# A change to a kernel

A Trainium2 kernel in raw Bass. Each change is traced through the code before it is run; then its result is given, and at the end why.

## The inputs

From the reference program:

~~~python
D_MODEL = 1024
BATCH = 1
SEQ = 256
DEPTH = 1
HEAD_DIM = 64
D_MIX = D_MODEL
MOBA_HEADS = (D_MIX // 2) // HEAD_DIM
NSA_HEADS = (D_MIX // 2) // HEAD_DIM
NSA_KV_GROUPS = 2
MOBA_BLOCK = 256
MOBA_TOPK = 3
MOBA_QCHUNK = 32
NSA_CMP_LEN = 32
NSA_CMP_STRIDE = 16
NSA_CMP_HIDDEN = 256
NSA_SLC_BLOCK = 64
NSA_SLC_TOPN = 16
NSA_WINDOW = 512
NSA_QCHUNK = 64
NSA_N_GATES = 3
REL_BUCKETS = 32
REL_MAX_EXACT = REL_BUCKETS // 2
REL_MAX_DIST = 128
N_BIAS_HEADS = MOBA_HEADS + NSA_HEADS
D_FF = 2816
RMS_EPS = 1e-6
PROJ_SIZES = (MOBA_HEADS * HEAD_DIM,) * 3 + (NSA_HEADS * HEAD_DIM,) + (NSA_KV_GROUPS * HEAD_DIM,) * 6 + (NSA_HEADS * NSA_N_GATES,)
D_IN_PROJ = sum(PROJ_SIZES)
PROJ_SPLITS = tuple(int(s) for s in np.cumsum(PROJ_SIZES)[:-1])
MIX_WIDTH = D_MODEL
PLE_DIM = 256
DA_WIDTH = MIX_WIDTH // 2
DA_HEADS = 4
DA_V_DIM = DA_WIDTH // DA_HEADS
DA_HEAD_DIM = DA_V_DIM // 2
ROT_DIM = DA_HEAD_DIM // 4
ROPE_THETA = 500000.0
Q_BLOCK = 128
HG_HEADS = 4
CHUNK = 64
def setup_inputs(seed=0):
    out = dict(first_inputs(seed))
    for name, value in second_inputs(seed + 1).items():
        if name != "x":
            out[name + "_2"] = value
    return out
def setup_inputs(seed=0):
    import zlib
    import numpy as np
    out = dict(_drawn_inputs(seed))
    spreads = {}
    factors = {'cmp_pos_k': 3.38,
     'lam_q1_2': 6.765,
     'lam_k1_2': 5.739,
     'lam_q2_2': 174.272,
     'hg_lb_gamma_2': 3.766,
     'hg_norm_g_2': 2.847,
     'ffn_conv_b_2': 6.377,
     'norm_ple_g_2': 21.254,
     'lam_k2_2': 64.0,
     'da_subln_g_2': 3.359,
     'norm_ffn_g_2': 2.862}
    for name, (base, spread) in spreads.items():
        noise = np.random.default_rng([zlib.crc32(name.encode()), seed]).standard_normal(out[name].shape)
        drawn = base * np.exp(spread * noise) if base else spread * noise
        out[name] = jnp.asarray(drawn.astype(out[name].dtype))
    for name, factor in factors.items():
        out[name] = (out[name] * factor).astype(out[name].dtype)
    return out
~~~

## The kernel

This version passes the check below. Parts that the changes do not touch are left out, as marked.

~~~python
import math
from contextlib import ExitStack
import numpy as np
import concourse.bass as bass
from concourse import mybir
F32 = mybir.dt.float32
F32R = mybir.dt.float32r
BF16 = mybir.dt.bfloat16
I32 = mybir.dt.int32
ALU = mybir.AluOpType
ACT = mybir.ActivationFunctionType
AX = mybir.AxisListType
P = 128
S = 256
M = S // P
D = 1024
KT = D // P
DFF = 2816
HID = 256
STEPS = DFF // HID
HD = 64
UNIT = 1024
RING = 6
# ... lines 24 to 43 left out
U_IN2 = U_FFN2 + 6 * STEPS
U_OUT2 = U_IN2 + 32
# ... lines 46 to 49 left out
R_GAIN = 0
# ... lines 51 to 56 left out
C_ID = 0
# ... lines 58 to 81 left out
def program(nc, t, out):
    ctx = ExitStack()
    with ctx:
# ... lines 85 to 87 left out
        def sem(name):
            if name not in sems:
                sems[name] = ctx.enter_context(nc.semaphore(name))
            return sems[name]
# ... lines 92 to 95 left out
        xg = sb("xg", KT * S)
        xhi = sb("x_hi", KT * S, F32R)
        xlo = sb("x_lo", KT * S, F32R)
        hhi = sb("h_hi", 2 * S, F32R)
        hlo = sb("h_lo", 2 * S, F32R)
        sg = sb("sg", 2 * HID)
        hb = sb("hb", M * 2 * HID)
        cv = sb("cv", 2 * S)
# ... lines 104 to 109 left out
        ARENA = 19800
        arena = sb("arena", ARENA)
        bank = [ctx.enter_context(nc.psum_tensor(f"bank{i}", [P, 512], F32)) for i in range(8)]
        def av(off, shape, p0=0, np_=P, tensor=arena, row=ARENA):
            n = 1
            for s_ in shape:
                n *= s_
            dims, step = [], n
            for s_ in shape:
                step //= s_
                dims.append([step, s_])
            return bass.AP(tensor=tensor[:].tensor, offset=p0 * row + off, ap=[[row, np_]] + dims)
        def raw_ap(tensor, row, off, dims, p0=0, np_=P):
            return bass.AP(tensor=tensor[:].tensor, offset=p0 * row + off, ap=[[row, np_]] + dims)
# ... lines 124 to 126 left out
            def take(self, n):
                self.at += n
                assert self.at <= ARENA, self.at
                return self.at - n
# ... lines 131 to 136 left out
        KC = a1.take(512)
        VC = a1.take(512)
# ... lines 139 to 158 left out
        a2 = Place()
        STG2 = a2.take(2 * 1024)
        HQ = a2.take(2 * 1024)
        HK = a2.take(2 * 1024)
        TA = a2.take(2 * 1024)
        TB = a2.take(1024)
        QT0 = a2.take(1024)
        AT = a2.take(2048)
        HV = a2.take(1024)
        HGS = a2.take(1024)
        DQT = a2.take(1024)
        DKT = a2.take(1024)
# ... lines 171 to 177 stand in the diff
        lam_in = hb[:, 256:512]
        subln = hb[:, 768:896]
        hnorm = hb[:, 896:1024]
        posi = sb("posi", M, I32)
        SS, MS, RSTD = 0, 2, 4
        NM, DEN, RC, CF = 8, 160, 208, 256
        GATES = 32
        RST8, LB, OML, LBT, LAM, LAMT = 304, 308, 316, 324, 340, 344
        COS, SIN, TRIG = 352, 368, 384
        DNM, DDEN, DRC, CW = 0, 448, 464, 496
        QSS, QMS, QR = 80, 96, 112
        CMX, CDEN, CRC, CCF = 80, 96, 112, 128
        def sm(off, n=1, p0=0, np_=P):
            return small[p0:p0 + np_, off:off + n]
        ident = con[:, C_ID:C_ID + P]
# ... lines 193 to 201 left out
        def chunk_T(tensor, c):
            m, n = divmod(c, 2)
            return tensor[:, n * 4 * S:(n + 1) * 4 * S].rearrange("p (k s) -> p k s", k=4)[:, :, m * P:(m + 1) * P]
        def bank4(b):
            return bank[b][:, :].rearrange("p (k s) -> p k s", k=4)
# ... lines 207 to 216 left out
        BLOCK1_COLS = {U_KW: 2560, U_KC: 2048, U_QB: 1536, U_QA: 0, U_KA: 512, U_VA: 1024}
        def x_chunk(c):
# ... lines 219 to 227 stand in the diff
            return raw_ap(arena, ARENA, base + pr * 512, [[1024 + h, 2], [2 * h, 256 // h], [1, h]])
        def growth(pr, h, keys):
# ... lines 230 to 239 left out
        def _(sp):
            def room(u):
                sp.wait_ge(sem("lo_done"), u - RING + 1)
            def dst(slot):
                return raw[:, slot * UNIT:(slot + 1) * UNIT]
            def load_cols(u, slot, w, k0, c0, width):
                for kk in range(2):
                    sp.dma_start(dst(slot)[:, kk * 512:kk * 512 + width],
                                 w[(k0 + kk) * P:(k0 + kk + 1) * P, c0:c0 + width]
                                 ).then_inc(sem(f"landed{slot}"), 16)
# ... lines 250 to 284 left out
            def blockload(u, w, c0, width=512):
                for j in range(4):
                    room(u + j)
                    load_cols(u + j, (u + j) % RING, w, 2 * j, c0, width)
# ... lines 289 to 302 left out
            def load_rows(n):
                for _ in range(n):
                    if rest:
                        to, r0, nr, src = rest.pop(0)
# ... lines 307 to 315 left out
            for base, name in ((U_CK, "cmp_w1_k"), (U_CV, "cmp_w1_v")):
# ... lines 317 to 319 left out
                for j in range(4):
                    room(base + j)
                    slot = (base + j) % RING
                    for b in range(2):
                        sp.dma_start(dst(slot)[:, b * 512:(b + 1) * 512].rearrange("p (k n) -> p k n", k=2),
                                     w1[:, 4 * j + 2 * b:4 * j + 2 * b + 2, :]).then_inc(sem(f"landed{slot}"), 16)
            for j in range(1, 4):
                load_qa(j)
            blockload(U_KA, w_in, 512)
            blockload(U_VA, w_in, 1024)
# ... lines 330 to 339 stand in the diff
                load_down((U_PLE + k) % RING, t["w_ple_2"][0], slice(k * P, (k + 1) * P))
            for n in range(2):
                blockload(U_GATE + 4 * n, t["w_ple_gate_2"][0], n * 512)
# ... lines 343 to 348 left out
        def _(pe):
            def three(out_, hi, lo, wh, wl, start, stop):
                pe.matmul(out_, hi, wh, start=start, stop=False)
                pe.matmul(out_, hi, wl, start=False, stop=False)
# ... lines 353 to 366 stand in the diff
                    for j in range(4):
                        if ready is not None and j % 2 == 0:
                            pe.wait_ge(sem("xlo_done"), ready + 2 * m + j // 2 + 1)
                        if m == 0:
                            pe.wait_ge(sem("lo_done"), u + j + 1)
                        slot = (u + j) % RING
                        wh = whi[:, slot * UNIT:(slot + 1) * UNIT].rearrange("p (k n) -> p k n", k=2)
                        wl = wlo[:, slot * UNIT:(slot + 1) * UNIT].rearrange("p (k n) -> p k n", k=2)
# ... lines 375 to 381 stand in the diff
                            last.then_inc(sem("tile0_full"), 1)
                        if nrm is not None and (m, j) == (0, 0):
# ... lines 384 to 386 left out
            def down_unit(slot, kt, first, stop=False):
                wh = whi[:, slot * UNIT:(slot + 1) * UNIT]
                wl = wlo[:, slot * UNIT:(slot + 1) * UNIT]
# ... lines 390 to 461 left out
            def norm_turn(nrm, src, ready, full, free, count):
                for c in range(4):
                    ready(c)
                    if count + c >= 2:
                        pe.wait_ge(free, count + c - 1)
                    m, n = divmod(c, 2)
                    for k in range(4):
                        mm = pe.transpose(bank[6 + c % 2][:, k * P:(k + 1) * P],
                                          src[:, m * D + n * 512 + k * P:m * D + n * 512 + (k + 1) * P], ident)
                    mm.then_inc(full, 1)
            def norm_chunk(n, c):
# ... lines 473 to 478 left out
                    pe.wait_ge(sem("xg_done"), 4 * n + c - 1)
                for k in range(4):
# ... lines 481 to 490 stand in the diff
                pe.wait_ge(sem("pj_done"), STG_AFTER[g])
# ... lines 492 to 641 left out
            def o_ready(c):
# ... lines 643 to 650 stand in the diff
                tile_passes(base + 4, (3, 5), between=between)
# ... lines 652 to 658 stand in the diff
                    for m in range(M):
                        src = av(STG2 + STG2_AT[p] * 1024 + m * 512 + (2 * (g % 2) + q) * P, [P])
                        mm = pe.transpose(bank[2 + g % 2][:, q * S + m * P:q * S + (m + 1) * P], src, ident)
# ... lines 662 to 668 stand in the diff
                    pe.wait_ge(sem("ksum_done"), 1)
                    pe.wait_ge(sem("t2_done0"), 1)
                    pe.wait_ge(sem("t2_done1"), 1)
                elif L == 1:
                    pe.wait_ge(sem("hq_init"), 1)
                else:
# ... lines 675 to 682 stand in the diff
                        at = hd * S + blk * P
                        if 1 <= L <= 7:
# ... lines 685 to 694 left out
                        else:
                            k, q = av(HK + 1024 + hd * S + P, [P]), av(HQ + hd * S, [P])
# ... lines 697 to 702 stand in the diff
                    continue
                if p >= 2:
                    pe.wait_ge(sem("pk_done"), 2 * (p if p >= 5 else p - 1))
                for j in range(4):
                    u = U_IN2 + 4 * p + j
                    pe.wait_ge(sem("lo_done"), u + 1)
# ... lines 709 to 768 stand in the diff
            for k in range(2):
                for m in range(M):
# ... lines 771 to 782 left out
        def _(act):
            def split(v):
                if v >= UNITS:
                    return
                slot = v % RING
                act.wait_ge(sem(f"landed{slot}"), 32 * (v // RING + 1))
                if v >= RING:
                    act.wait_ge(sem("w_used"), v - RING + 1)
                act.activation(whi[:, slot * UNIT:(slot + 1) * UNIT], raw[:, slot * UNIT:(slot + 1) * UNIT],
                               ACT.Copy).then_inc(sem("hi_done"), 1)
            def split_step(base, i, j):
                v0 = base + 4 + j
                slot = v0 % RING
# ... lines 796 to 801 left out
                    act.wait_ge(sem("xg_done"), 4 * n + c + 1)
                    act.activation(chunk_T(xhi, c), chunk_T(xg, c), ACT.Copy).then_inc(sem("xhi_done"), 1)
# ... lines 804 to 912 left out
                act.activation(sm(SIN, 16), sm(TRIG, 16), ACT.Sin).then_inc(sem("trig_done"), 1)
                act.activation(sm(COS, 16), sm(TRIG + 16, 16), ACT.Sin).then_inc(sem("trig_done"), 1)
# ... lines 915 to 957 left out
            def exp(a):
                for m, (lo_, n) in enumerate(((0, P), (P, S))):
# ... lines 960 to 963 left out
                    act.activation(av(EX + o, [n]), av(SC + o, [n]), ACT.Exp, scale=-1.0,
                                   bias=sm(NM + 2 * (a % 2) + m),
                                   accum_out=sm(DEN + 2 * a + m)).then_inc(sem("exp_done"), 1)
# ... lines 967 to 995 left out
                    small_functions()
# ... lines 997 to 1004 stand in the diff
                norm_hi(nrm, (2,))
                squares(st, x, (0,))
                split(base + 5 + RING)
                norm_hi(nrm, (3,))
                squares(st, x, (1,))
                roots(st)
                for j in (6, 7):
                    split(base + j + RING)
# ... lines 1013 to 1020 left out
            def staged2(p):
                u_end = U_IN2 + 4 * p + 4
# ... lines 1023 to 1037 stand in the diff
                act.wait_ge(sem("t2_full"), g + 1)
                act.activation(av(TA + (1024 if fwd else 0) + (g % 2) * 512, [512]), bank[2 + g % 2][:, :],
# ... lines 1040 to 1045 stand in the diff
                        staged2(p)
# ... lines 1047 to 1078 stand in the diff
            act.activation(hhi[:, :], bank[0][:, :], ACT.Copy).then_inc(sem("phi_done"), 1)
            for j in range(4):
# ... lines 1081 to 1084 left out
            for n in range(2):
                if n == 0:
                    act.wait_ge(sem("w_used"), U_GATE + 4)
                for m in range(M):
                    if n == 1:
                        act.wait_ge(sem("tile0_full") if m == 0 else sem("w_used"), TILE0_ALL if m == 0 else UNITS)
                    act.activation(av(STG2 + 512 * (2 * n + m), [512]), bank[(0, 6)[n] + m][:, :], ACT.Sigmoid,
                                   scale=sm(RSTD + m)).then_inc(sem("gate_done"), 1)
            for m in range(M):
                act.wait_ge(sem("nx_ready"), 27 + m)
                act.wait_ge(sem("ss_done"), 14 + m)
                act.activation(junk[:, :], x[:, m * D:(m + 1) * D], ACT.Square,
                               accum_out=sm(SS + m)).then_inc(sem("ss_done"), 1)
# ... lines 1098 to 1100 left out
        def _(dve):
            def split(v):
                if v >= UNITS:
                    return
                s_ = slice((v % RING) * UNIT, (v % RING + 1) * UNIT)
                dve.wait_ge(sem("hi_done"), v + 1)
                dve.tensor_tensor(wlo[:, s_], raw[:, s_], whi[:, s_].bitcast(F32), ALU.subtract
                                  ).then_inc(sem("lo_done"), 1)
# ... lines 1109 to 1114 left out
            def scaled(n, gain, c):
                dve.wait_ge(sem("nt_full"), 4 * n + c + 1)
                g = cols_a[:, gain + 4 * (c % 2):gain + 4 * (c % 2) + 4].unsqueeze(2).to_broadcast([P, 4, P])
                dve.tensor_tensor(chunk_T(xg, c), bank4(6 + c % 2), g, ALU.mult).then_inc(sem("xg_done"), 1)
# ... lines 1119 to 1124 left out
            def rstd(n):
                dve.wait_ge(sem("ss_done"), 2 * n + 2)
                dve.tensor_scalar(sm(MS, 2), sm(SS, 2), 1.0 / D, EPS, ALU.mult, ALU.add).then_inc(sem("ms_done"), 1)
# ... lines 1128 to 1136 stand in the diff
                scaled(n, gain, 0)
                update(2)
# ... lines 1139 to 1322 left out
                dve.tensor_scalar(sm(LAM), sm(LAM), LAMBDA_INIT, None, ALU.subtract).then_inc(sem("lam_done"), 1)
# ... lines 1324 to 1498 left out
                dve.wait_ge(sem("ohi_done"), c + 1)
                dve.tensor_tensor(chunk_T(xlo, c), bank4(6 + c % 2), chunk_T(xhi, c).bitcast(F32), ALU.subtract
                                  ).then_inc(sem("olo_done"), 1)
# ... lines 1502 to 1512 left out
            dve.tensor_copy(sm(RST8, 2), sm(RSTD, 2)).then_inc(sem("rst8_done"), 1)
            rstd(4)
            dve.wait_ge(sem("rst8_done"), 1)
            dve.tensor_tensor(sm(RSTD, 2), sm(RSTD, 2), sm(RST8, 2), ALU.mult).then_inc(sem("rst8_done"), 1)
# ... lines 1517 to 1531 stand in the diff
                o = {0: QT0, 1: QT0 + 512, 6: DQT, 7: DQT + 512, 8: DKT, 9: DKT + 512}[g]
                dve.tensor_copy(av(o, [512]), bank[2 + g % 2][:, :]).then_inc(sem(f"t2_done{g % 2}"), 1)
            def forget(g):
                z = 0 if g < 4 else 1
                dve.wait_ge(sem("sig_done"), g - 1)
                for q in range(2):
                    hd = 2 * (g % 2) + q
                    o = av(TA + (1024 if z == 0 else 0) + hd * S, [S])
                    dve.tensor_scalar(o, o, sm(OML + 4 * z + hd), sm(LB + 4 * z + hd), ALU.mult, ALU.add
                                      ).then_inc(sem("f_done"), 1)
            def hg_prepare():
                dve.wait_ge(sem("f_done"), 8)
                dve.wait_ge(sem("t2_done0"), 1)
                dve.wait_ge(sem("t2_done1"), 1)
# ... lines 1546 to 1557 left out
                                      ).then_inc(sem("t_prod"), 1)
# ... lines 1559 to 1565 stand in the diff
                        dve.wait_ge(sem("hq_init"), 1)
                        dve.wait_ge(sem("t_prod"), 6)
                        dve.wait_ge(sem("k_done"), 8)
                    if L >= 2:
                        dve.wait_ge(sem("grown_dve"), 2 * (L - 2) + pr + 1)
                        dve.wait_ge(sem("grown_k"), L - 1)
# ... lines 1572 to 1577 left out
                if L >= 1:
                    dve.wait_ge(sem("at_done"), n - 1)
                if L == 0:
                    dve.tensor_copy(raw_ap(arena, ARENA, AT + pr * 1024, [[512, 2], [384, 2], [1, P]]), data
                                    ).then_inc(sem("at_done"), 1)
                elif L <= 7:
                    dve.copy_predicated(raw_ap(arena, ARENA, AT + pr * 1024, [[512, 2], [384, 2], [1, P]]),
                                        raw_ap(con, C_ALL, C_LEVEL + (L - 1) * P, [[0, 2], [0, 2], [1, P]]).bitcast(I32),
                                        data).then_inc(sem("at_done"), 1)
# ... lines 1587 to 1612 stand in the diff
                dve.reciprocal(sm(DRC + 4 * h, 4), sm(DDEN + 4 * h, 4)).then_inc(sem("drc_done"), 1)
                dve.wait_ge(sem("drc_done"), 2 * h + 1)
                dve.tensor_scalar(sm(DRC + 4 * h + 2, 2), sm(DRC + 4 * h + 2, 2), sm(LAM), None, ALU.mult
                                  ).then_inc(sem("drc_done"), 1)
                dve.wait_ge(sem("drc_done"), 2 * h + 2)
                for m in range(M):
                    e1 = av(DE + 512 + m * S, [S])
                    dve.tensor_scalar(e1, e1, sm(DRC + 4 * h + 2 + m), None, ALU.mult).then_inc(sem("e1_done"), 1)
                if h >= 1:
                    dve.wait_ge(sem("dwt_full"), h)
                for m in range(M):
# ... lines 1624 to 1658 stand in the diff
                                          ).then_inc(sem("quad_out"), 1)
# ... lines 1660 to 1672 stand in the diff
            dve.tensor_tensor(hlo[:, :], bank[0][:, :], hhi[:, :].bitcast(F32), ALU.subtract).then_inc(sem("plo_done"), 1)
            for j in range(4):
# ... lines 1675 to 1697 left out
        def _(pool):
            def lo(n):
                for c in range(4):
                    pool.wait_ge(sem("xhi_done"), 4 * n + c + 1)
# ... lines 1702 to 1714 left out
                pool.dma_start(hb[:, 768 + i * P:896 + i * P], t[name][0].partition_broadcast(P)).then_inc(sem("vec_in"), 16)
# ... lines 1716 to 1718 left out
            pool.wait_ge(sem("vec_in"), 32)
# ... lines 1720 to 1732 left out
            for z in range(2):
                for g in range(2):
                    pool.wait_ge(sem(f"t2_done{g}"), 2 + z)
                    for q in range(2):
                        hd = 2 * g + q
# ... lines 1738 to 1741 left out
            def rotate(n, p):
                base = STG2 + 1024 * STG2_AT[p]
                pool.wait_ge(sem("trig_done"), 2)
                pool.wait_ge(sem("pk_done"), 2 * (p + 1))
                x1, x2 = (raw_ap(arena, ARENA, base + o, [[512, 2], [HD, 8], [1, 8]]) for o in (0, 8))
                c, s_ = (raw_ap(small, 512, o, [[8, 2], [0, 8], [1, 8]]) for o in (COS, SIN))
                r = [av(ROT + 128 * i, [2, 8, 8]) for i in range(4)]
                if n:
                    pool.wait_ge(sem("rot_done"), 6 * n)
                for i, (a_, b_) in enumerate(((x1, c), (x2, s_), (x2, c), (x1, s_))):
                    pool.tensor_tensor(r[i], a_, b_, ALU.mult).then_inc(sem("rot_done"), 1)
                pool.wait_ge(sem("rot_done"), 6 * n + 4)
                pool.tensor_tensor(x1, r[0], r[1], ALU.subtract).then_inc(sem("rot_done"), 1)
                pool.tensor_tensor(x2, r[2], r[3], ALU.add).then_inc(sem("rot_done"), 1)
            def grow(L):
                h = 1 << (L - 1)
                pool.wait_ge(sem("lv_full"), 2 * L + 2)
                if L == 1:
                    pool.wait_ge(sem("t_prod"), 6)
                else:
# ... lines 1762 to 1777 stand in the diff
            for m in range(M):
# ... lines 1779 to 1790 left out
def kernel(**inputs):
# ... lines 1792 to 1800 left out
    t["con"] = nc.dram_tensor("in_constants", (P, C_ALL), F32, kind="ExternalInput").ap()
# ... lines 1802 to 1805 left out
~~~

## The check

Each version is built for the chip and then run in the instruction-level simulator with its race detector on. The run must end, and the outputs must be finite and agree with the reference within bounds. A version can fail by a data race, a semaphore race, a deadlock, NaN or inf, wrong values, a read of memory that it has not written, or a refusal by the build. The simulator fills memory that was never written with NaN and refuses most reads of bytes that still belong to an earlier tile. The race detector takes semaphore waits and drains, with what follows from them, as order. Queue order serves between TensorE's matmuls and transposes, except in the row-tile case below; on another engine it does not order a compute instruction's write after an earlier compute instruction's read, whatever the distance. It also counts as data races, when nothing orders them, two engines on one PSUM bank and 32-partition quadrant, reads included; two matmuls from different row tiles of one tiling mode into one bank and quadrant; and two Pool instructions in which different Q7 cores both read or both write the same 16 partitions, the cores being counted from each operand's start partition. A wait on an engine's compute instruction covers its earlier compute instructions. Most reads of SBUF or PSUM bytes last written under another tensor's name are refused, padding included.

## Change 1, to the kernel above

~~~diff
--- before.py
+++ after.py
@@ -171,7 +171,7 @@
         DV = a2.take(1024)
         DE = a2.take(1024)
         DW = a2.take(512)
-        DWT = a2.take(512)
+        DWT = TA
         KSUM, ROT, PIN = DE, DW, STG2
         T_AT = {1: (arena, ARENA, TA), 2: (arena, ARENA, TB), 4: (cv, 2 * S, 0), 8: (sg, 2 * HID, 0),
                 16: (sg, 2 * HID, 256), 32: (sg, 2 * HID, 384), 64: (sg, 2 * HID, 448)}
@@ -219,9 +219,20 @@
             m, n = divmod(c, 2)
             return x[:, m * D + n * 512:m * D + n * 512 + 512]
         BANKS2 = [(4, 5) if p_ in (1, 3) else (0, 1) for p_ in range(8)]
-        T2_FIRST = {0: 0, 1: 2, 2: 4, 4: 6, 5: 8}
-        STG2_AT = {0: 0, 1: 1, 2: 0, 4: 1, 5: 0}
-        STG2_FREE = {0: 0, 1: 0, 2: 2, 4: 4, 5: 6}
+        T2_FIRST = {0: 0, 1: 2, 2: 4, 3: 6, 4: 8}
+        STG2_AT = {0: 0, 1: 1, 2: 0, 3: 1, 4: 0}
+        STG2_FREE = {0: 0, 1: 0, 2: 2, 3: 4, 4: 6}
+        OT_CHUNKS = (1, 3, 0, 2)
+        OT_BANKS = (7, 6, 7, 6)
+        OUT2_ORDER = (2, 3, 0, 1)
+        QUAD_SQ = ((cv[:, :], sg[:, :]), (av(DE, [512]), av(DE + 512, [512])))
+        def levels_at(p, j):
+            if p < 4:
+                return ()
+            if p < 6:
+                return (4 * (p - 4) + j,)
+            k = 4 * (p - 6) + j
+            return (8 + 2 * k, 9 + 2 * k) if k < 5 else ()
         def halves_of(tensor, row, off, h):
             return raw_ap(tensor, row, off, [[2 * h, 64 // h], [1, h]])
         def grown(base, pr, h):
@@ -330,10 +341,13 @@
             for n in range(2):
                 blockload(U_OUT1 + 4 * n, t["w_out"][0], n * 512)
             ffn(U_FFN2, t["w_ffn2_gate"][0], t["w_ffn2_up"][0], t["w_ffn2_down"][0])
-            for p, c in enumerate((1536, 2048, 2560, 3072, 0, 512, 1024, 3584)):
+            for p, c in enumerate((1536, 2048, 2560, 0, 512, 3584, 3072, 1024)):
                 blockload(U_IN2 + 4 * p, t["w_in_2"][0], c)
             for n in range(2):
-                blockload(U_OUT2 + 4 * n, t["w_out_2"][0], n * 512)
+                for j in range(4):
+                    room(U_OUT2 + 4 * n + j)
+                    load_cols(U_OUT2 + 4 * n + j, (U_OUT2 + 4 * n + j) % RING, t["w_out_2"][0],
+                              2 * (j if n else OUT2_ORDER[j]), n * 512, 512)
             ffn(U_FFN3, t["w_ffn_gate_2"][0], t["w_ffn_up_2"][0], t["w_ffn_down_2"][0])
             for k in range(2):
                 room(U_PLE + k)
@@ -353,14 +367,15 @@
                 return pe.matmul(out_, lo, wh, start=False, stop=stop)
             def xT(tensor, k, m):
                 return tensor[:, k * S + m * P:k * S + (m + 1) * P]
-            def k_unit(slot, j, banks, w=512):
+            def k_unit(slot, j, banks, w=512, at=None):
+                at = j if at is None else at
                 wh = whi[:, slot * UNIT:(slot + 1) * UNIT].rearrange("p (k n) -> p k n", k=2)
                 wl = wlo[:, slot * UNIT:(slot + 1) * UNIT].rearrange("p (k n) -> p k n", k=2)
                 for m in range(M):
                     for kk in range(2):
-                        k = 2 * j + kk
+                        k = 2 * at + kk
                         last = three(bank[banks[m]][:, 0:w], xT(xhi, k, m), xT(xlo, k, m),
-                                     wh[:, kk, 0:w], wl[:, kk, 0:w], k == 0, k == KT - 1)
+                                     wh[:, kk, 0:w], wl[:, kk, 0:w], (j, kk) == (0, 0), (j, kk) == (3, 1))
                 last.then_inc(sem("w_used"), 1)
             def tile_passes(u, banks, w=512, ready=None, nrm=None, between=None):
                 for m in range(M):
@@ -375,7 +390,7 @@
                         for kk in range(2):
                             k = 2 * j + kk
                             last = three(bank[banks[m]][:, 0:w], xT(xhi, k, m), xT(xlo, k, m),
-                                         wh[:, kk, 0:w], wl[:, kk, 0:w], k == 0, k == KT - 1)
+                                         wh[:, kk, 0:w], wl[:, kk, 0:w], (j, kk) == (0, 0), (j, kk) == (3, 1))
                         if m == M - 1:
                             last.then_inc(sem("w_used"), 1)
                         elif j == 3:
@@ -481,10 +496,10 @@
                     mm = pe.transpose(bank[6 + c % 2][:, k * P:(k + 1) * P],
                                       x[:, m * D + h * 512 + k * P:m * D + h * 512 + (k + 1) * P], ident)
                 mm.then_inc(sem("nt_full"), 1)
-            def kblock(u, banks, w=512, between=None):
+            def kblock(u, banks, w=512, between=None, order=(0, 1, 2, 3)):
                 for j in range(4):
                     pe.wait_ge(sem("lo_done"), u + j + 1)
-                    k_unit((u + j) % RING, j, banks, w)
+                    k_unit((u + j) % RING, j, banks, w, order[j])
                     if between:
                         between(j)
             def tgroup(g, src):
@@ -643,8 +658,8 @@
                 pe.wait_ge(sem("o_done"), 24)
             norm_turn(0, xg, o_ready, sem("ot_full"), sem("olo_done"), 0)
             pe.wait_ge(sem("olo_done"), 4)
-            def out_proj(base, nxt):
-                kblock(base, (2, 4))
+            def out_proj(base, nxt, order=(0, 1, 2, 3), halfway=None):
+                kblock(base, (2, 4), between=halfway, order=order)
                 def between(m, j):
                     if (m, j) in ((0, 2), (1, 0), (1, 1)):
                         norm_chunk(nxt, {(0, 2): 0, (1, 0): 1, (1, 1): 2}[m, j])
@@ -652,7 +667,7 @@
             out_proj(U_OUT1, 2)
             ffn(1, U_FFN2)
             def tgroup2(g, p):
-                pe.wait_ge(sem("rot_done") if p >= 4 else sem("pk_done"), 6 * (p - 3) if p >= 4 else 2 * (p + 1))
+                pe.wait_ge(sem("rot_done") if p >= 3 else sem("pk_done"), 6 * (p - 2) if p >= 3 else 2 * (p + 1))
                 if g >= 2:
                     pe.wait_ge(sem(f"t2_done{g % 2}"), g // 2)
                 for q in range(2):
@@ -662,7 +677,7 @@
                 mm.then_inc(sem("t2_full"), 1)
             def level(n):
                 L, pr = divmod(n, 2)
-                b = bank[4 + 2 * (L % 2) + pr]
+                b = bank[4 + pr]
                 if L == 0:
                     if pr == 0:
                         pe.wait_ge(sem("pk_done"), 8)
@@ -675,8 +690,8 @@
                     pe.wait_ge(sem("grown_dve"), 2 * (L - 2) + pr + 1)
                     if pr == 1:
                         pe.wait_ge(sem("grown_pool"), L - 1)
-                if L >= 2:
-                    pe.wait_ge(sem("at_done"), 2 * (L - 2) + pr + 1)
+                if L >= 1:
+                    pe.wait_ge(sem("at_done"), n - 1)
                 for hh in range(2):
                     hd = 2 * pr + hh
                     for blk in range(2):
@@ -697,6 +712,45 @@
                         c = (2 * hh + blk) * P
                         mm = pe.matmul(b[:, c:c + P], k, q, start=True, stop=True)
                 mm.then_inc(sem("lv_full"), 1)
+            def da_scores(h):
+                if h == 0:
+                    pe.wait_ge(sem("t2_done0"), 5)
+                    pe.wait_ge(sem("t2_done1"), 5)
+                else:
+                    pe.wait_ge(sem("dwt_done"), h)
+                for i in range(2):
+                    for m in range(M):
+                        mm = pe.matmul(bank[6 + i][:, m * S:(m + 1) * S], av(DQT + h * S + m * P, [P], 64 * i, 64),
+                                       av(DKT + h * S, [S], 64 * i, 64), start=True, stop=True)
+                    mm.then_inc(sem("ds_full"), 1)
+            def da_turn(h):
+                pe.wait_ge(sem("dw_done"), 2 * h + 2)
+                for k in range(2):
+                    for m in range(M):
+                        mm = pe.transpose(bank[6][:, k * S + m * P:k * S + (m + 1) * P],
+                                          av(DW + m * S + k * P, [P]), ident)
+                mm.then_inc(sem("dwt_full"), 1)
+            def hg_out():
+                pe.wait_ge(sem("at_done"), 18)
+                pe.wait_ge(sem("pk_done"), 14)
+                for m in range(M):
+                    for hd in range(4):
+                        for k in range(2):
+                            mm = pe.matmul(bank[2 + m][:, hd * P:(hd + 1) * P],
+                                           av(AT + hd * 512 + k * S + m * P, [P]),
+                                           av(HV + k * 512 + hd * P, [P]), start=(k == 0), stop=(k == 1))
+                mm.then_inc(sem("ho_full"), 1)
+            def ot_turn(i):
+                m, n = divmod(OT_CHUNKS[i], 2)
+                pe.wait_ge(sem("quad_out"), 2 if i < 2 else 4)
+                if i < 2:
+                    pe.wait_ge(sem("dwt_done"), 4)
+                else:
+                    pe.wait_ge(sem("olo_done"), 3 + i)
+                for k in range(4):
+                    mm = pe.transpose(bank[OT_BANKS[i]][:, k * P:(k + 1) * P],
+                                      xg[:, m * D + n * 512 + k * P:m * D + n * 512 + (k + 1) * P], ident)
+                mm.then_inc(sem("ot_full"), 1)
             for p in range(8):
                 if p == 0:
                     tile_passes(U_IN2, (0, 1), ready=12, nrm=3)
@@ -709,60 +763,34 @@
                     k_unit(u % RING, j, BANKS2[p])
                     if j >= 2 and p - 1 in T2_FIRST:
                         tgroup2(T2_FIRST[p - 1] + j - 2, p - 1)
-                    if p >= 4:
-                        level(4 * (p - 4) + j)
-            level(16)
-            level(17)
-            def da_scores(h):
-                if h == 0:
-                    pe.wait_ge(sem("t2_done0"), 5)
-                    pe.wait_ge(sem("t2_done1"), 5)
-                    pe.wait_ge(sem("at_done"), 16)
-                if h == 1:
-                    pe.wait_ge(sem("at_done"), 18)
-                if h >= 2:
-                    pe.wait_ge(sem("de_done"), 4 * (h - 1))
-                for i in range(2):
-                    b = bank[(6, 4)[h % 2] + i]
-                    for m in range(M):
-                        mm = pe.matmul(b[:, m * S:(m + 1) * S], av(DQT + h * S + m * P, [P], 64 * i, 64),
-                                       av(DKT + h * S, [S], 64 * i, 64), start=True, stop=True)
-                    mm.then_inc(sem("ds_full"), 1)
-            def da_out(h):
-                pe.wait_ge(sem("dw_done"), 2 * h + 2)
-                if h == 0:
-                    pe.wait_ge(sem("pk_done"), 16)
-                if h >= 2:
-                    pe.wait_ge(sem("dwt_done"), h - 1)
-                for k in range(2):
-                    for m in range(M):
-                        mm = pe.transpose(bank[h % 2][:, k * S + m * P:k * S + (m + 1) * P],
-                                          av(DW + m * S + k * P, [P]), ident)
-                mm.then_inc(sem("dwt_full"), 1)
-                pe.wait_ge(sem("dwt_done"), h + 1)
-                for m in range(M):
+                    for n in levels_at(p, j):
+                        level(n)
+                    if p >= 6:
+                        k = 4 * (p - 6) + j
+                        if k == 5:
+                            hg_out()
+                        if k % 2 == 0:
+                            da_scores(k // 2)
+                        else:
+                            da_turn(k // 2)
+            for i in range(2):
+                ot_turn(i)
+            pe.wait_ge(sem("pk_done"), 16)
+            for m in range(M):
+                for h in range(4):
+                    if m == 0:
+                        pe.wait_ge(sem("dwt_done"), h + 1)
                     for k in range(2):
-                        mm = pe.matmul(bank[2 + m][:, h * P:(h + 1) * P], av(DWT + k * S + m * P, [P]),
+                        mm = pe.matmul(bank[m][:, h * P:(h + 1) * P], av(DWT + 512 * h + k * S + m * P, [P]),
                                        av(DV + k * 512 + h * P, [P]), start=(k == 0), stop=(k == 1))
                 mm.then_inc(sem("do_full"), 1)
-            da_scores(0)
-            for h in range(4):
-                if h < 3:
-                    da_scores(h + 1)
-                da_out(h)
-            pe.wait_ge(sem("at_done"), 18)
-            pe.wait_ge(sem("de_done"), 16)
-            for m in range(M):
-                for hd in range(4):
-                    for k in range(2):
-                        mm = pe.matmul(bank[4 + m][:, hd * P:(hd + 1) * P], av(AT + hd * 512 + k * S + m * P, [P]),
-                                       av(HV + k * 512 + hd * P, [P]), start=(k == 0), stop=(k == 1))
-            mm.then_inc(sem("ho_full"), 1)
-            def o_ready2(c):
-                pe.wait_ge(sem("quad_out"), 4)
-            norm_turn(0, xg, o_ready2, sem("ot_full"), sem("olo_done"), 4)
-            pe.wait_ge(sem("olo_done"), 8)
-            out_proj(U_OUT2, 4)
+            pe.wait_ge(sem("olo_done"), 6)
+            def halfway(j):
+                if j == 1:
+                    for i in (2, 3):
+                        ot_turn(i)
+                    pe.wait_ge(sem("olo_done"), 8)
+            out_proj(U_OUT2, 4, OUT2_ORDER, halfway)
             ffn(2, U_FFN3, conv=True)
             norm_chunk(5, 3)
             pe.wait_ge(sem("p_in"), 16 * M)
@@ -997,8 +1025,8 @@
             for c in range(4):
                 act.wait_ge(sem("ot_full"), c + 1)
                 act.activation(chunk_T(xhi, c), bank4(6 + c % 2), ACT.Copy).then_inc(sem("ohi_done"), 1)
-            def out_proj(base, nrm, st):
-                for j in range(4):
+            def out_proj(base, nrm, st, first=0):
+                for j in range(first, 4):
                     split(base + j + RING)
                 norm_hi(nrm, (0, 1))
                 split(base + 4 + RING)
@@ -1023,15 +1051,15 @@
                 act.wait_ge(sem("w_used"), u_end)
                 if STG2_FREE.get(p, 0):
                     act.wait_ge(sem("t2_full"), STG2_FREE[p])
-                if p == 7:
+                if p == 5:
                     for m in range(M):
                         act.activation(av(HGS + 512 * m, [512]), bank[m][:, :], ACT.Silu, scale=sm(RSTD + m)
                                        ).then_inc(sem("pk_done"), 1)
                     return
-                o = {3: HV, 6: DV}[p] if p in (3, 6) else STG2 + 1024 * STG2_AT[p]
-                if p in (0, 4):
+                o = {6: HV, 7: DV}[p] if p > 5 else STG2 + 1024 * STG2_AT[p]
+                if p in (0, 3):
                     act.wait_ge(sem("rst8_done"), 2 if p == 0 else 3)
-                act.activation(av(o, [512]), bank[BANKS2[p][0]][:, :], ACT.Copy, scale=sm(RST8 if p == 4 else RSTD)
+                act.activation(av(o, [512]), bank[BANKS2[p][0]][:, :], ACT.Copy, scale=sm(RST8 if p == 3 else RSTD)
                                ).then_inc(sem("pk_done"), 1)
             def sigmoids(g):
                 fwd = g < 4
@@ -1040,6 +1068,25 @@
                                ACT.Sigmoid).then_inc(sem("sig_done"), 1)
                 act.activation(av(HK + (0 if fwd else 1024) + (g % 2) * 512, [512]), bank[2 + g % 2][:, :],
                                ACT.Sigmoid, scale=-1.0).then_inc(sem(f"t2_done{g % 2}"), 1)
+            def da_exp(h):
+                for i in range(2):
+                    act.wait_ge(sem("dnm_done"), 2 * h + i + 1)
+                    if h >= 1:
+                        act.wait_ge(sem("dw_done"), 2 * h)
+                    for m in range(M):
+                        act.activation(av(DE + i * 512 + m * S, [S]), bank[6 + i][:, m * S:(m + 1) * S],
+                                       ACT.Exp, bias=sm(TRIG + 4 * h + 2 * i + m),
+                                       accum_out=sm(DDEN + 4 * h + 2 * i + m)).then_inc(sem("de_done"), 1)
+            def quad_squares(k):
+                for m in range(M):
+                    act.wait_ge(sem("do_full") if k else sem("ho_full"), 1 + m if k else 1)
+                    act.activation(QUAD_SQ[k][m], bank[(2, 0)[k] + m][:, :], ACT.Square).then_inc(sem("sq_done"), 1)
+            def quad_root(k):
+                act.wait_ge(sem("qms_done"), 2 * k + 2)
+                act.activation(sm(QR + 8 * k, 8), sm(QMS + 8 * k, 8), ACT.Sqrt).then_inc(sem("qr_done"), 1)
+            def ot_hi(i):
+                act.wait_ge(sem("ot_full"), 4 + i + 1)
+                act.activation(chunk_T(xhi, OT_CHUNKS[i]), bank4(OT_BANKS[i]), ACT.Copy).then_inc(sem("ohi_done"), 1)
             for p in range(8):
                 for j in range(4):
                     if j == 3:
@@ -1047,32 +1094,26 @@
                     split(U_IN2 + 4 * p + j + RING)
                     if j >= 2 and p in (2, 3):
                         sigmoids(2 * (p - 1) + j - 2)
-            def da_exp(h):
-                for i in range(2):
-                    act.wait_ge(sem("dnm_done"), 2 * h + i + 1)
-                    if h >= 1:
-                        act.wait_ge(sem("dw_done"), 2 * h)
-                    for m in range(M):
-                        act.activation(av(DE + i * 512 + m * S, [S]), bank[(6, 4)[h % 2] + i][:, m * S:(m + 1) * S],
-                                       ACT.Exp, bias=sm(TRIG + 4 * h + 2 * i + m),
-                                       accum_out=sm(DDEN + 4 * h + 2 * i + m)).then_inc(sem("de_done"), 1)
-            for h in range(4):
-                da_exp(h)
-                act.wait_ge(sem("dwt_full"), h + 1)
-                if h >= 1:
-                    act.wait_ge(sem("do_full"), h)
-                act.activation(av(DWT, [512]), bank[h % 2][:, :], ACT.Copy).then_inc(sem("dwt_done"), 1)
-            for k in range(2):
-                act.wait_ge(sem("do_full") if k == 0 else sem("ho_full"), 4 if k == 0 else 1)
-                for m in range(M):
-                    dst = ((cv, sg), (raw_ap(arena, ARENA, DE, [[1, 512]]), raw_ap(arena, ARENA, DE + 512, [[1, 512]])))[k][m]
-                    act.activation(dst[:, :], bank[2 + 2 * k + m][:, :], ACT.Square).then_inc(sem("sq_done"), 1)
-                act.wait_ge(sem("qms_done"), 2 * k + 2)
-                act.activation(sm(QR + 8 * k, 8), sm(QMS + 8 * k, 8), ACT.Sqrt).then_inc(sem("qr_done"), 1)
-            for c in range(4):
-                act.wait_ge(sem("ot_full"), 4 + c + 1)
-                act.activation(chunk_T(xhi, c), bank4(6 + c % 2), ACT.Copy).then_inc(sem("ohi_done"), 1)
-            out_proj(U_OUT2, 4, 5)
+                    if p >= 6:
+                        k = 4 * (p - 6) + j
+                        if k == 6:
+                            quad_root(0)
+                        if k % 2 == 0:
+                            da_exp(k // 2)
+                        else:
+                            act.wait_ge(sem("dwt_full"), k // 2 + 1)
+                            act.activation(av(DWT + 512 * (k // 2), [512]), bank[6][:, :], ACT.Copy
+                                           ).then_inc(sem("dwt_done"), 1)
+                        if k == 5:
+                            quad_squares(0)
+            for i in range(2):
+                ot_hi(i)
+            quad_squares(1)
+            quad_root(1)
+            split(U_OUT2 + RING)
+            for i in (2, 3):
+                ot_hi(i)
+            out_proj(U_OUT2, 4, 5, first=1)
             ffn(2, U_FFN3, 5, conv=True)
             norm_hi(5)
             act.wait_ge(sem("pT_full"), 1)
@@ -1128,9 +1169,9 @@
                 dve.wait_ge(sem("ms_done"), 2 * n + 1)
                 dve.reciprocal(sm(MS, 2), sm(MS, 2)).then_inc(sem("ms_done"), 1)
                 dve.wait_ge(sem("rstd_done"), n + 1)
-            def out_proj(base, n, gain, st):
+            def out_proj(base, n, gain, st, first=0):
                 update = add_proj(base)
-                for j in range(4):
+                for j in range(first, 4):
                     split(base + j + RING)
                 update(0)
                 update(1)
@@ -1517,15 +1558,15 @@
             dve.wait_ge(sem("rst8_done"), 2)
             dve.tensor_scalar(sm(RST8, 2), sm(RSTD, 2), HD ** -0.5, None, ALU.mult).then_inc(sem("rst8_done"), 1)
             def staged2(p):
-                if p == 7:
+                if p == 5:
                     return
                 dve.wait_ge(sem("w_used"), U_IN2 + 4 * p + 4)
                 if STG2_FREE.get(p, 0):
                     dve.wait_ge(sem("t2_full"), STG2_FREE[p])
-                o = {3: HV, 6: DV}[p] + 512 if p in (3, 6) else STG2 + 1024 * STG2_AT[p] + 512
-                if p == 4:
+                o = {6: HV, 7: DV}[p] + 512 if p > 5 else STG2 + 1024 * STG2_AT[p] + 512
+                if p == 3:
                     dve.wait_ge(sem("rst8_done"), 3)
-                dve.tensor_scalar(av(o, [512]), bank[BANKS2[p][1]][:, :], sm(RST8 + 1 if p == 4 else RSTD + 1), None, ALU.mult
+                dve.tensor_scalar(av(o, [512]), bank[BANKS2[p][1]][:, :], sm(RST8 + 1 if p == 3 else RSTD + 1), None, ALU.mult
                                   ).then_inc(sem("pk_done"), 1)
             def turned2(g):
                 dve.wait_ge(sem("t2_full"), g + 1)
@@ -1559,7 +1600,7 @@
             def level(n):
                 L, pr = divmod(n, 2)
                 h = 1 << max(L - 1, 0)
-                b = bank[4 + 2 * (L % 2) + pr]
+                b = bank[4 + pr]
                 dve.wait_ge(sem("lv_full"), n + 1)
                 if 1 <= L <= 7:
                     if L == 1 and pr == 0:
@@ -1587,26 +1628,11 @@
                 else:
                     dve.tensor_copy(raw_ap(arena, ARENA, AT + pr * 1024 + P, [[512, 2], [P, 2], [1, P]]), data
                                     ).then_inc(sem("at_done"), 1)
-            for p in range(8):
-                for j in range(4):
-                    if j == 3:
-                        staged2(p)
-                    split(U_IN2 + 4 * p + j + RING)
-                    if j >= 2 and p in (1, 5, 6):
-                        turned2(T2_FIRST[p - 1] + j - 2)
-                    if j >= 2 and p in (2, 3):
-                        forget(2 * (p - 1) + j - 2)
-                    if (p, j) == (3, 3):
-                        hg_prepare()
-                    if p >= 4:
-                        level(4 * (p - 4) + j)
-            level(16)
-            level(17)
             def da_max(h):
                 for i in range(2):
                     dve.wait_ge(sem("ds_full"), 2 * h + i + 1)
                     dve.tensor_reduce(sm(TRIG + 4 * h + 2 * i, 2),
-                                      bank[(6, 4)[h % 2] + i][:, :].rearrange("p (m s) -> p m s", m=2),
+                                      bank[6 + i][:, :].rearrange("p (m s) -> p m s", m=2),
                                       AX.X, ALU.max, negate=True).then_inc(sem("dnm_done"), 1)
             def da_weights(h):
                 dve.wait_ge(sem("de_done"), 4 * h + 4)
@@ -1624,35 +1650,28 @@
                     dve.wait_ge(sem("e1_done"), 2 * h + m + 1)
                     dve.scalar_tensor_tensor(av(DW + m * S, [S]), av(DE + m * S, [S]), sm(DRC + 4 * h + m),
                                              av(DE + 512 + m * S, [S]), ALU.mult, ALU.add).then_inc(sem("dw_done"), 1)
-            dve.wait_ge(sem("trig_done"), 2)
-            dve.wait_ge(sem("lam_done"), 1)
-            dve.wait_ge(sem("at_done"), 18)
-            da_max(0)
-            for h in range(4):
-                if h < 3:
-                    da_max(h + 1)
-                da_weights(h)
-            def quads(k):
+            def quad_sums(k):
                 for m in range(M):
-                    src = ((cv, sg), (raw_ap(arena, ARENA, DE, [[1, 512]]), raw_ap(arena, ARENA, DE + 512, [[1, 512]])))[k][m]
                     dve.wait_ge(sem("sq_done"), 2 * k + m + 1)
-                    dve.tensor_reduce(sm(QSS + 8 * k + 4 * m, 4), src[:, :].rearrange("p (h d) -> p h d", h=4),
+                    dve.tensor_reduce(sm(QSS + 8 * k + 4 * m, 4), QUAD_SQ[k][m].rearrange("p (h d) -> p h d", h=4),
                                       AX.X, ALU.add).then_inc(sem("qss_done"), 1)
                 dve.wait_ge(sem("qss_done"), 2 * k + 2)
                 dve.tensor_scalar(sm(QMS + 8 * k, 8), sm(QSS + 8 * k, 8), 1.0 / P, EPS, ALU.mult, ALU.add
                                   ).then_inc(sem("qms_done"), 1)
                 dve.wait_ge(sem("qms_done"), 2 * k + 1)
                 dve.reciprocal(sm(QMS + 8 * k, 8), sm(QMS + 8 * k, 8)).then_inc(sem("qms_done"), 1)
+            def quad_scale(k):
                 dve.wait_ge(sem("qr_done"), k + 1)
+                c0 = 512 * (1 - k)
                 for m in range(M):
-                    o = xg[:, m * D + 512 * k:m * D + 512 * (k + 1)].rearrange("p (h d) -> p h d", h=4)
-                    dve.tensor_tensor(o, bank[2 + 2 * k + m][:, :].rearrange("p (h d) -> p h d", h=4),
+                    o = xg[:, m * D + c0:m * D + c0 + 512].rearrange("p (h d) -> p h d", h=4)
+                    dve.tensor_tensor(o, bank[(2, 0)[k] + m][:, :].rearrange("p (h d) -> p h d", h=4),
                                       raw_ap(small, 512, QR + 8 * k + 4 * m, [[1, 4], [0, P]]), ALU.mult
                                       ).then_inc(sem("qn_done"), 1)
                 for m in range(M):
                     dve.wait_ge(sem("qn_done"), 2 * k + m + 1)
-                    o = xg[:, m * D + 512 * k:m * D + 512 * (k + 1)]
-                    if k == 0:
+                    o = xg[:, m * D + c0:m * D + c0 + 512]
+                    if k == 1:
                         dve.wait_ge(sem("vec_done"), 1)
                         o3 = o.rearrange("p (h d) -> p h d", h=4)
                         dve.tensor_tensor(o3, o3, raw_ap(hb, 1024, 768, [[0, 4], [1, P]]), ALU.mult
@@ -1660,13 +1679,43 @@
                     else:
                         dve.wait_ge(sem("hgs_done"), 2)
                         dve.tensor_tensor(o, o, av(HGS + 512 * m, [512]), ALU.mult).then_inc(sem("quad_out"), 1)
-            quads(0)
-            quads(1)
-            for c in range(4):
-                dve.wait_ge(sem("ohi_done"), 4 + c + 1)
-                dve.tensor_tensor(chunk_T(xlo, c), bank4(6 + c % 2), chunk_T(xhi, c).bitcast(F32), ALU.subtract
+            def ot_lo(i):
+                dve.wait_ge(sem("ohi_done"), 4 + i + 1)
+                c = OT_CHUNKS[i]
+                dve.tensor_tensor(chunk_T(xlo, c), bank4(OT_BANKS[i]), chunk_T(xhi, c).bitcast(F32), ALU.subtract
                                   ).then_inc(sem("olo_done"), 1)
-            out_proj(U_OUT2, 4, R_GAIN + 32, 5)
+            dve.wait_ge(sem("trig_done"), 2)
+            dve.wait_ge(sem("lam_done"), 1)
+            for p in range(8):
+                for j in range(4):
+                    k = 4 * (p - 6) + j
+                    if k >= 0 and k % 2:
+                        da_weights(k // 2)
+                    if j == 3:
+                        staged2(p)
+                    split(U_IN2 + 4 * p + j + RING)
+                    if j >= 2 and p in (1, 4, 5):
+                        turned2(T2_FIRST[p - 1] + j - 2)
+                    if j >= 2 and p in (2, 3):
+                        forget(2 * (p - 1) + j - 2)
+                    if (p, j) == (3, 3):
+                        hg_prepare()
+                    for n in levels_at(p, j):
+                        level(n)
+                    if k == 6:
+                        quad_sums(0)
+                    if k >= 0 and k % 2 == 0:
+                        da_max(k // 2)
+                    if k == 6:
+                        quad_scale(0)
+            for i in range(2):
+                ot_lo(i)
+            quad_sums(1)
+            quad_scale(1)
+            split(U_OUT2 + RING)
+            for i in (2, 3):
+                ot_lo(i)
+            out_proj(U_OUT2, 4, R_GAIN + 32, 5, first=1)
             ffn(2, U_FFN3, 5, conv=True)
             norm_x(5, R_PLE, add_ffn(2, U_FFN3, 1.0))
             dve.wait_ge(sem("phi_done"), 1)
@@ -1762,16 +1811,14 @@
                     pool.wait_ge(sem("grown_pool"), L - 1)
                 pool.tensor_tensor(grown(HK, 1, h), grown(HK, 1, h), growth(1, h, True), ALU.mult
                                    ).then_inc(sem("grown_pool"), 1)
+            rotate(0, 3)
             grow(1)
-            rotate(0, 4)
-            grow(2)
-            grow(3)
-            rotate(1, 5)
-            for L in range(4, 8):
+            rotate(1, 4)
+            for L in range(2, 8):
                 grow(L)
+            pool.wait_ge(sem("vec_in"), 32)
             for m in range(M):
-                pool.wait_ge(sem("pk_done"), 15 + m)
-                pool.wait_ge(sem("vec_in"), 32)
+                pool.wait_ge(sem("pk_done"), 11 + m)
                 o = av(HGS + 512 * m, [4, P])
                 pool.tensor_tensor(o, o, raw_ap(hb, 1024, 896, [[0, 4], [1, P]]), ALU.mult).then_inc(sem("hgs_done"), 1)
             lo(4)
~~~

### Trace

1. The hunks in order.
 - `DWT = TA`: four 512-column slices in TA (2048 columns).
 - The tables T2_FIRST, STG2_AT and STG2_FREE are renumbered. OT_CHUNKS, OT_BANKS, OUT2_ORDER, QUAD_SQ and `levels_at` are new.
 - SP: column order of `w_in_2`; row order of the first half of `w_out_2`.
 - PE: `k_unit` takes `at`, and start/stop go by `(j, kk)`; `kblock` takes an order; `out_proj` takes halfway. `tgroup2` uses rot_done from p=3.
 - PE `level`: banks 4 and 5 only, and an at_done wait from L=1. Scores, turns and `hg_out` join the loop, `ot_turn` comes after it; the DA output goes to banks 0 and 1.
 - ACT: p=5 is the Silu and p=6/7 write HV/DV; exp, DWT copies, squares and roots join the loop.
 - DVE: the same reordering; quad k=0 is now the HG half.
 - Pool: rotate(0,3), grow(1), rotate(1,4), grow(2..7); HGS waits on pk_done 11 and 12.

2. Columns. Old p=3..7 held 3072, 0, 512, 1024, 3584. New p=3..7 hold 0, 512, 3584, 3072, 1024: q, k, gate, HV, DV. The targets agree: `{6: HV, 7: DV}`, Silu at p=5, `RST8 if p == 3`. Groups 6,7 come from p=3 and land in DQT; 8,9 come from p=4 and land in DKT. DVE calls `turned2` at p=4 and p=5, giving 6,7 and 8,9. All matched.

3. Staging reuse. p=3 writes slot 1 after t2_full 4 (groups 2,3 of p=1). p=4 writes slot 0 after t2_full 6 (groups 4,5 of p=2). Both earlier readers are covered.

4. Can ACT and DVE increments confuse pk_done? PE p=5 waits 10, p=6 waits 12, p=7 waits 14. Level 0 waits 8 inside p=4. ACT cannot stage p before w_used of p, so each target is met by one set: 5+5, then ACT's two Silu increments (11, 12), then 7+6... corrected: after p=6 ACT has 8 and DVE 6, total 14. Pool's 11+m therefore means Silu tile m. `hg_out` at 14 has HV. The final wait for 16 has DV and frees banks 0,1. The counts hold.

5. Does Pool's order deadlock? rotate(0,3) needs pk_done 8, available in p=3, j=3; its rot_done 6 serves group 6 at p=4, j=2. grow(1) needs lv_full 4, level 3 at p=4, j=3. rotate(1,4) needs 10, which PE also needs to start p=5; group 8 needs rot_done 12 at p=5, j=2. grow(2) needs lv_full 6, level 5 at p=5, j=1; level 7 at j=3 needs grown_pool 2. No cycle.

6. Levels in banks 4 and 5. Level n waits at_done n-1, which is the DVE read of level n-2, the last user of that bank. Level 2 waits 1 and level 17 waits 16. Level 0 waits pk_done 8, which ends both readings of p=3 from banks (4,5). `levels_at` yields 0..3, 4..7, then pairs 8,9 to 16,17 at k=0..4, eighteen in all. Level 10 needs grown_dve 7, which follows DVE level 8 at k=0.

7. The DA interleave, k=0 and k=1. PE issues levels 8,9 and scores(0) into banks 6,7. DVE runs levels 8,9 and then `da_max(0)`. ACT exps on dnm_done. At k=1 DVE does `da_weights(0)` first, needing de_done 4 from ACT's k=0. PE `da_turn(0)` waits dw_done 2, which follows every max and exp read of bank 6. ACT copies on dwt_full 1. scores(1) waits dwt_done 1, freeing bank 6; bank 7's exp reads are earlier on ACT. The two row tiles (64*i) write separate banks, 6 and 7.

8. k=3 and k=7, where `staged2` meets the loop. ACT waits w_used of the block, and PE's k_unit comes before its levels and turn, so that wait is met. DVE's weights(1) need de_done 8 from ACT's k=2. At k=7 weights(3) need de_done 16 from ACT's k=6. DVE's split needs ACT's split in the same j, which stands before ACT's dwt_full wait. The ring of six units keeps the next k_unit supplied. No circle.

9. DWT over TA. TA is T_AT[1], read by the table products and by L=1 growth. The first ACT write follows dwt_full 1, behind PE levels 8..11. These waited for grown_pool 3 and later DVE counts, which cover grow(1) and all earlier DVE reads of TA. Slices 2 and 3 come later still. The DA matmul reads slice h after dwt_done h+1. Closed.

10. cv and sg hold tables 4..64. `quad_squares(0)` writes them after ho_full, and `hg_out` waited at_done 18, covering DVE's earlier reads; level 17 waited for grown_pool 7. Banks 2,3 were last read by `turned2(8)` and `(9)`, covered by t2_done 5 at scores(0).

11. k=6. ACT: split, `quad_root(0)`, `da_exp(3)`. DVE: split, `quad_sums(0)`, `da_max(3)`, `quad_scale(0)`. The root needs qms_done 2 from sums; sums need sq_done from ACT's k=5; scale needs qr_done and hgs_done 2. Pool reaches HGS after grow(7), lv_full 16, which is level 15 at k=3. xg's earlier readers, xhi and Pool's xlo, finished before PE's last p=0 matmuls, and those precede these writes.

12. Tail. Chunks 1,3 are the columns from 512, the HG half, written as `c0 = 512 * (1 - k)`. `ot_turn(0)` and `(1)` wait quad_out 2 and dwt_done 4, freeing banks 7 and 6. Writing xhi follows ot_full, hence after PE's p=7 reads. do_full is incremented once per m, matching `1 + m if k else 1`. Squares(1) into DE follow do_full, behind dw_done 8. `ot_turn(2)` and `(3)` wait olo_done 5 and 6, the lows of banks 7 and 6.

13. out_proj. Order (2,3,0,1) takes k tiles 4..7 first, the rows SP loads with `2 * OUT2_ORDER[j]`. The first matmul sets start and the last stop: j=0, kk=0 and j=3, kk=1. The Trainium skill (PSUM) says the first matmul of a group must reset has_written; it does. Between j=1 and j=2 the other chunks are turned and olo_done 8 waited. ACT and DVE split U_OUT2+6 before ot_hi(2); that needs w_used from j=0 only, already issued. The loop has split through U_OUT2+5, and `first=1` resumes at +7 without a gap. Banks 2,4 were freed by quad_out and at_done 18.

14. Early waits on DVE: lam_done and trig_done now stand before the p loop. Their producers are printed earlier, in block-1 code (lines 913 and 1322), and nothing called inside the loop is seen to produce them. The p_in load into PIN stands in omitted lines; STG2's last projection reader is now earlier (p=5), so no printed order shrinks.

15. No fault is found. The riskiest new access is the DWT write over TA, closed by dwt_full behind the grown_pool and grown_dve waits. The forecast is a pass, with residual risk in the omitted level and p_in lines.

Verdict before the run: it passes the check (chance of passing: 85 in 100).

### Result

The version passed the check.

## Why change 1 passed

A near version failed with a data race:

~~~text
RaceCondition: Single-core race (core 0)
WRITE(x_hi) without proper synchronization with prior op READ(x_hi) which is PE instruction #3226, but this WRITE is only synchronized with PE instructions through #3224.
Prior Instruction I-3294 :  PE Matmult out=[dt.float32@bank5_set:[[512, 128], [1, 512]]] in=[dt.float32r@w_lo_set:[[6144, 128], [1, 512]], dt.float32r@x_hi_set+128:[[2048, 128], [1, 128]]] start_tensor_calc=False stop_tensor_calc=False tile_size=(128, 128) tile_position=(0, 0) 
[cut]
~~~

From that version to this one:

~~~diff
--- before.py
+++ after.py
@@ -348,5 +348,5 @@
                     room(U_OUT2 + 4 * n + j)
                     load_cols(U_OUT2 + 4 * n + j, (U_OUT2 + 4 * n + j) % RING, t["w_out_2"][0],
-                              2 * OUT2_ORDER[j], n * 512, 512)
+                              2 * (j if n else OUT2_ORDER[j]), n * 512, 512)
             ffn(U_FFN3, t["w_ffn_gate_2"][0], t["w_ffn_up_2"][0], t["w_ffn_down_2"][0])
             for k in range(2):
@@ -378,5 +378,5 @@
                                      wh[:, kk, 0:w], wl[:, kk, 0:w], (j, kk) == (0, 0), (j, kk) == (3, 1))
                 last.then_inc(sem("w_used"), 1)
-            def tile_passes(u, banks, w=512, ready=None, nrm=None, between=None, order=(0, 1, 2, 3)):
+            def tile_passes(u, banks, w=512, ready=None, nrm=None, between=None):
                 for m in range(M):
                     for j in range(4):
@@ -389,5 +389,5 @@
                         wl = wlo[:, slot * UNIT:(slot + 1) * UNIT].rearrange("p (k n) -> p k n", k=2)
                         for kk in range(2):
-                            k = 2 * order[j] + kk
+                            k = 2 * j + kk
                             last = three(bank[banks[m]][:, 0:w], xT(xhi, k, m), xT(xlo, k, m),
                                          wh[:, kk, 0:w], wl[:, kk, 0:w], (j, kk) == (0, 0), (j, kk) == (3, 1))
@@ -664,5 +664,5 @@
                     if (m, j) in ((0, 2), (1, 0), (1, 1)):
                         norm_chunk(nxt, {(0, 2): 0, (1, 0): 1, (1, 1): 2}[m, j])
-                tile_passes(base + 4, (3, 5), between=between, order=order)
+                tile_passes(base + 4, (3, 5), between=between)
             out_proj(U_OUT1, 2)
             ffn(1, U_FFN2)
~~~

The easiest place to break is reordering `w_out_2` in `out_proj`. During its second half, the next norm overwrites `x_hi` and `x_lo` while the matmuls still read them. `between` turns chunk 2, which is row tile 1, k 0..3, at `(1, 1)`. ACT's `norm_hi(nrm, (2,))` then rewrites that part of `xhi`. With `k = 2 * j + kk`, units j=0 and j=1 have already read k 0..3 of tile 1, and the transposes queued after them carry that order to ACT through `nt_full` and `xg_done`. Only `kblock`, the first half, takes `OUT2_ORDER`; for the second half SP loads natural rows through `2 * (j if n else OUT2_ORDER[j])`.

The near version used `k = 2 * order[j] + kk` there. Units j=0,1 then read k 4..7, and k 0 of tile 1 was first read at j=2, after the turn. The message matches: the matmul writes `bank5` (tile 1, second half) and reads `x_hi_set+128`, which is k=0, m=1. The write was ordered only through PE #3224, the read is #3226. It names no writing instruction; `norm_hi` of chunk 2 is the likely one. The deciding rule is the checker's: a write after another engine's read needs order, from waits or drains and what follows from them, that covers that read.

On a chip. No chip run of this version is shown, and a pass in the simulator leaves that open.

The trace in hindsight. The forecast was right. Step 13 came nearest: it closed the start/stop flags, the first half's rows and `olo_done` 8. It never asked why `tile_passes` keeps natural k order, nor tested chunk 2's overwrite of `xhi` against the second half's reads, so the main risk stayed unexamined. In step 14, the `lam_done` producer is line 1323, not 1322. Step 9's "grown_pool 3" is level 9's wait; level 11 waits 4, a stronger cover. Steps 9 and 10 rest partly on left-out readers of TA, cv and sg. Step 14's producers of `trig_done` and `lam_done` are printed, but it rests on the left-out code around them and on the left-out p_in load. The simulator pass settles these doubts for this build in the simulator only.

To carry over. When the contraction order of a projection changes while the next norm already refills its operand buffers, list for each refilled chunk the last matmul that reads it, and check that this matmul precedes the turn that releases the write.
